# A change to a kernel

A Trainium2 kernel in raw Bass. Each change is traced through the code before it is run; then its result is given, and at the end why.

## The inputs

From the reference program:

~~~python
D_MODEL = 1024
BATCH = 1
SEQ = 256
DEPTH = 2
N_EVEN = (DEPTH + 1) // 2
N_ODD = DEPTH // 2
NORM_EPS = 1e-6
HEAD_DIM = 64
ROPE_DIM = HEAD_DIM // 4
ROPE_THETA = 500000.0
MASK_NEG = -1e30
RWKV_HEADS = 8
RWKV_WIDTH = RWKV_HEADS * HEAD_DIM
RWKV_DECAY_RANK = 32
RWKV_A_RANK = 32
RWKV_GATE_RANK = 96
RWKV_GN_EPS = 64e-5
RWKV_COLS = 3 * RWKV_WIDTH + RWKV_DECAY_RANK + RWKV_A_RANK + RWKV_GATE_RANK
RWKV_SPLITS = [RWKV_WIDTH, 2 * RWKV_WIDTH, 3 * RWKV_WIDTH, 3 * RWKV_WIDTH + RWKV_DECAY_RANK, 3 * RWKV_WIDTH + RWKV_DECAY_RANK + RWKV_A_RANK]
NSA_Q_HEADS = 8
NSA_KV_HEADS = 2
NSA_GROUP = NSA_Q_HEADS // NSA_KV_HEADS
NSA_WIDTH = NSA_Q_HEADS * HEAD_DIM
NSA_KV_WIDTH = NSA_KV_HEADS * HEAD_DIM
NSA_COLS = NSA_WIDTH + 6 * NSA_KV_WIDTH + 3 * NSA_Q_HEADS
NSA_SPLITS = [NSA_WIDTH + i * NSA_KV_WIDTH for i in range(7)]
CMP_BLOCK = 32
CMP_STRIDE = 16
CMP_HIDDEN = 2 * HEAD_DIM
SLC_BLOCK = 64
SLC_TOPN = 16
SLC_Q_CHUNK = 64
WINDOW = 512
WIN_BLOCK = 128
~~~

The reference program's inputs, by name, type and shape:

~~~text
x: float32 [1, 256, 1024]
norm_mix: float32 [2, 1024]
norm_ffn: float32 [2, 1024]
norm_final: float32 [1024]
hyb_w_in: float32 [1, 1024, 3000]
hyb_w_out: float32 [1, 1024, 1024]
rwkv_mu: float32 [1, 1696]
rwkv_w0: float32 [1, 512]
rwkv_w_up: float32 [1, 32, 512]
rwkv_a0: float32 [1, 512]
rwkv_a_up: float32 [1, 32, 512]
rwkv_g_up: float32 [1, 96, 512]
rwkv_k_k: float32 [1, 512]
rwkv_k_a: float32 [1, 512]
rwkv_r_k: float32 [1, 8, 64]
rwkv_gn_w: float32 [1, 512]
rwkv_gn_b: float32 [1, 512]
nsa_pe_k: float32 [1, 32, 64]
nsa_w1_k: float32 [1, 2048, 128]
nsa_b1_k: float32 [1, 128]
nsa_w2_k: float32 [1, 128, 64]
nsa_pe_v: float32 [1, 32, 64]
nsa_w1_v: float32 [1, 2048, 128]
nsa_b1_v: float32 [1, 128]
nsa_w2_v: float32 [1, 128, 64]
ssm_w_in: float32 [1, 1024, 5152]
ssm_conv_w: float32 [1, 4, 3072]
ssm_conv_b: float32 [1, 3072]
ssm_dt_bias: float32 [1, 32]
ssm_a_log: float32 [1, 32]
ssm_d: float32 [1, 32]
ssm_norm_w: float32 [1, 2048]
ssm_w_out: float32 [1, 2048, 1024]
moe_wg: float32 [2, 1024, 4]
moe_bg: float32 [2, 4]
moe_we: float32 [2, 1024, 32]
moe_be: float32 [2, 32]
moe_w_gate: float32 [2, 32, 1024, 512]
moe_w_up: float32 [2, 32, 1024, 512]
moe_w_down: float32 [2, 32, 512, 1024]
~~~

## The kernel

This version passes the check below. Parts that the changes do not touch are left out, as marked.

~~~python
import math
import numpy as np
import concourse.bass as bass
from concourse import mybir
from contextlib import ExitStack
F32 = mybir.dt.float32
F32R = mybir.dt.float32r
U32 = mybir.dt.uint32
I32 = mybir.dt.int32
ALU = mybir.AluOpType
ACT = mybir.ActivationFunctionType
AX = mybir.AxisListType
P = 128
D = 1024
SEQ = 256
HALVES = SEQ // P
KD = D // P
BANK = 512
NEG = -1e30
HEADS, HD = 8, 64
RW = HEADS * HD
# ... lines 22 to 39 left out
CAP, CAP_S = 64, 32
# ... lines 41 to 50 left out
    at, out = 0, {}
# ... lines 52 to 55 left out
CHK = 64
BLK = 32
NCHK = SEQ // CHK
LEVELS = range(1, 6)
# ... lines 60 to 65 left out
FEAT, NFEAT = columns([("mu", 12), ("mu_wa", 1), ("mu_g", 1), ("w0", 4), ("a0", 4), ("k_k", 4),
# ... lines 67 to 71 left out
def shape_tables():
    c = np.zeros((P, NCONST), np.float32)
    def put(name, v):
        at, n = CONST[name]
# ... lines 76 to 97 left out
    tok = i[:, None] + P * np.arange(HALVES)[None, :]
# ... lines 99 to 110 left out
    put("levT", np.tile(lev[:CHK].transpose(2, 1, 0), (2, 1, 1)))
# ... lines 112 to 114 left out
        self.key, self.n, self.new = key, 0, new
    def one(self, mark=None):
        self.n += 1
        if mark is not None:
            assert mark not in self.new, mark
            self.new[mark] = (self.key, self.n)
        return 1
def build(nc, a, known, new):
    ctx = ExitStack()
    sem = lambda name: ctx.enter_context(nc.semaphore(name))
    pe_done, act_done, dve_done, pool_done = sem("pe_done"), sem("act_done"), sem("dve_done"), sem("pool_done")
    sems = {"pe": pe_done, "act": act_done, "dve": dve_done, "pool": pool_done}
    E = {k: Count(k, new) for k in sems}
    PE, AC, DV, PO = E["pe"], E["act"], E["dve"], E["pool"]
    def at(*mark):
        who, n = known.get(mark, ("pe", 1))
        return sems[who], n
    def sb(stack, name, shape, dt=F32):
        return stack.enter_context(nc.sbuf_tensor(name, shape, dt))
    sums = ctx.enter_context(nc.psum_tensor("sums", [P, HALVES, D], F32))
    bank = [ctx.enter_context(nc.psum_tensor(f"bank{i}", [P, BANK], F32)) for i in range(4)]
# ... lines 136 to 139 left out
    def C(name, rows=P):
        o, n = CONST[name]
        return cst[0:rows, o:o + n] if o < SHARED else cst_hyb[0:rows, o - SHARED:o - SHARED + n]
# ... lines 143 to 149 left out
    def take(pe, *job, pool=tuple(range(8))):
        n = turn["n"].get(pool, 0)
        turn["n"][pool] = n + 1
        b = pool[n % len(pool)]
        if turn["last"][b] is not None:
            pe.wait_ge(*at("read", *turn["last"][b]))
        turn["last"][b] = job
        new[("bank",) + job] = ("pe", b)
        return bank[b]
    def bank_of(*job):
        return bank[known.get(("bank",) + job, ("pe", 0))[1]]
    def rep(ap, n, axis=1):
        ap = ap.unsqueeze(axis)
        shape = list(ap.shape)
        shape[axis] = n
        return ap.to_broadcast(shape)
# ... lines 166 to 173 left out
        return (sums if tag in ("mix1", "final") else h)[:, t, :]
# ... lines 175 to 185 left out
    def norm_dve(dve, tag, std, rstd, hg, turns=True):
        def weighted(t):
            dve.wait_ge(*at("h", tag, t))
            nc.vector.tensor_tensor(hg[:, t, :], residual(tag, t), gain[:, :], ALU.mult).then_inc(
                dve_done, DV.one(("hg", tag, t)))
        dve.wait_ge(s_ld["gain"], 16 * (NORMS.index(tag) + 1))
# ... lines 192 to 196 left out
        for t in range(HALVES):
# ... lines 198 to 202 left out
            if turns:
                nc.vector.tensor_scalar(diag[:, t, :], C("ident"), rstd[:, t:t + 1], None, ALU.mult).then_inc(
# ... lines 205 to 208 left out
    def turn_pe(pe, tag, hg, tiles, pool=tuple(range(8))):
# ... lines 210 to 224 left out
    s_ld = {n: sem("ld_" + n) for n in ("x", "small", "gain", "w0", "w1", "w2", "par", "nsaw", "wj", "out", "rw", "ident")}
    loads = {n: 0 for n in s_ld}
    def got(name):
        return s_ld[name], loads[name]
    def load(eng, name, dst, src):
        loads[name] += 16
        eng.dma_start(dst, src).then_inc(s_ld[name], 16)
# ... lines 232 to 276 left out
    gain = Area(moe.at + 4 * 2 * KD * CAP_S)("gain", [P, D])
# ... lines 278 to 293 left out
    def load_chunk(sp, layer, e, c, slot, landed):
        src, half = (moe_srcs[layer][c % 2], c // 2) if c < 4 else (moe_srcs[layer][2], c - 4)
# ... lines 296 to 338 left out
    par = hyb("par", [P, 4 * RW])
# ... lines 340 to 365 left out
    gate = hyb("gate", [P, HALVES, RW])
    uT = hyb("uT", [P, KD, SEQ])
    qk = hyb("qk", [P, HALVES, 2 * HEADS, HD])
    bon = hyb("bon", [P, HALVES, HEADS])
# ... lines 370 to 376 left out
    flat = lambda ap, *dims: ap.rearrange("p " + " ".join(dims) + " -> p (" + " ".join(dims) + ")")
# ... lines 378 to 380 left out
    ar = front[:, 0:2 * D].rearrange("p (c x s) -> p c x s", c=4, x=2)
    vt = front[:, 2 * D:3 * D].rearrange("p (t d) -> p t d", t=HALVES)
    kt = front[:, 3 * D:4 * D].rearrange("p (t d) -> p t d", t=HALVES)
    pre = flat(uT[:, 0:4, :], "k", "t").rearrange("p (t d) -> p t d", t=HALVES)
    SL = HALVES * HEADS
    ring_ = flat(wr[:, :, :, :], "g", "k", "n")
    akr, xr_, wu = (ring_[:, 2 * D * i:2 * D * (i + 1)].rearrange("p (n x s) -> p n x s", n=SL, x=2) for i in range(3))
    lv = ring_[:, 6 * D:8 * D].rearrange("p (b n s) -> p b n s", b=2, n=SL)
    nrb = flat(z[:, :, :], "c", "t")[:, 0:3 * D].rearrange("p (n x s) -> p n x s", n=SL, x=3)
    qkf = flat(qk[:, :, :, :], "t", "n", "d")
    bh, kh = (qkf[:, D * i:D * (i + 1)].rearrange("p (c t) -> p c t", c=4) for i in range(2))
    kk2, rk = exc, dcy
    slots64 = lambda x: flat(x[:, :, :], "c", "t").rearrange("p (n s) -> p n s", n=SL)
    tri, triT, prod = slots64(amt), slots64(kk), slots64(kp)
# ... lines 395 to 397 left out
    S = dd[:, :, :].rearrange("p j (c s) -> p j c s", c=4)
# ... lines 399 to 401 left out
    gn_w, gn_b = par[:, 2 * RW:3 * RW], par[:, 3 * RW:4 * RW]
# ... lines 403 to 415 left out
    UNITS = [(t, br, g) for t in range(HALVES) for br in range(2) for g in range(KV)]
    LAST = LEVELS[-1]
    w_hyb = a["hyb_w_in"][0].rearrange("(k p) n -> p k n", p=P)
    wv_hyb = a["hyb_w_out"][0].rearrange("(k p) n -> p k n", p=P)
    slot = lambda t, e, c: t * HEADS + e * 4 + c
    at64 = lambda q: slice(CHK * q, CHK * q + CHK)
    head = lambda e, c: slice((2 * c + e) * HD, (2 * c + e + 1) * HD)
    chunk = lambda t, q: slice(t * P + CHK * q, t * P + CHK * (q + 1))
    tok = lambda t: slice(t * P, (t + 1) * P)
    with nc.Block(name="hyb", no_gpsimd_drain=True) as block:
        @block.sync
        def _(sp):
# ... lines 428 to 451 left out
            sp.wait_ge(*at("gup", 1))
            load_ahead(sp, 0, 0, hyb_fed)
            sp.wait_ge(*at("vt", 1))
            sp.wait_ge(*at("bt", 1))
            load(sp, "w2", zz[:, :, :].rearrange("p (k c) t -> p k (c t)", k=3), wv_hyb[:, 4:7, :])
            load(sp, "w2", wo_n[3], wv_hyb[:, 7, :])
            sp.wait_ge(*at("wu", 1, 1))
            for k in range(4):
                load(sp, "wj", wo_r[k], wv_hyb[:, k, :])
            sp.wait_ge(*at("attended", 3))
            load_ahead(sp, 0, hyb_fed, hyb_attended)
            sp.wait_ge(*at("qs", 1, 1))
            load_ahead(sp, 0, hyb_attended, hyb_carried)
            sp.wait_ge(*at("turnr", 1))
            load_ahead(sp, 0, hyb_carried, hyb_half)
        @block.vector
        def _(dve):
            V = nc.vector
            def go(ins, *mark):
                ins.then_inc(dve_done, DV.one(mark or None))
            def did(ins, *mark):
                go(ins, *mark)
                dve.wait_ge(dve_done, DV.n)
# ... lines 475 to 534 left out
            dve.wait_ge(s_ld["ident"], 16)
# ... lines 536 to 632 left out
            lev0, levT = C("lev0"), C("levT").rearrange("p (l s) -> p l s", s=CHK)
# ... lines 634 to 640 left out
            go(V.tensor_tensor(tri, tri, rep(C("ident64"), SL), ALU.add), "tri0")
            shifted(NV, 1)
            dve.wait_ge(dve_done, DV.n)
            for t in range(HALVES):
                for e in range(2):
                    dve.wait_ge(*at("bar", t, e))
                    go(V.tensor_tensor(nrb[:, slot(t, e, 0):slot(t, e, 4), 0:2, :],
                                       bank_of("bar", t, e)[:, :].rearrange("p (c x s) -> p c x s", c=4, x=2),
# ... lines 649 to 655 stand in the diff
                    dve.wait_ge(*at("kar", t, e))
# ... lines 657 to 673 stand in the diff
                                           ALU.add), "read", name, l, g)
# ... lines 675 to 707 stand in the diff
            for t in range(HALVES):
                dve.wait_ge(*at("wu", t, 1))
                go(V.tensor_copy(wu[:, slot(t, 1, 0):slot(t, 1, 4), :, :],
                                 bank_of("wu", t, 1)[:, :].rearrange("p (c x s) -> p c x s", c=4, x=2)),
                   "read", "wu", t, 1)
# ... lines 713 to 717 left out
            def maps(j):
                dve.wait_ge(*at("qm", j))
# ... lines 720 to 729 left out
                did(V.tensor_tensor(S[:, j + 1], gs[:, j - 1], rep(scl[:, :, j], HD, 2), ALU.mult), "S", j + 1)
# ... lines 731 to 737 left out
            for t in range(HALVES):
                rows = slice(0, P) if t else slice(CHK, P)
                dve.wait_ge(*at("read", "y", t))
                for e in range(2):
                    dve.wait_ge(*at("qs", t, e))
                    go(V.tensor_tensor(byhead(mixr[rows, t, :])[:, e], byhead(mixr[rows, t, :])[:, e],
                                       bank_of("qs", t, e)[rows, 0:256].rearrange("p (c i) -> p c i", c=4),
                                       ALU.add), "read", "qs", t, e)
                dve.wait_ge(dve_done, DV.n)
                did(V.tensor_reduce(st8[:, t, :], Y[:, t], AX.X, ALU.add))
                did(V.tensor_scalar(st8[:, t, :], st8[:, t, :], 1.0 / HD, None, ALU.mult))
# ... lines 749 to 754 stand in the diff
                did(V.tensor_tensor(Y[:, t], Y[:, t], rep(st8[:, t, :], HD, 2), ALU.mult))
                did(V.tensor_tensor(mixr[:, t, :], mixr[:, t, :], gate[:, t, :], ALU.mult))
                did(V.tensor_tensor(mixr[:, t, :], mixr[:, t, :], pre[:, t, :], ALU.add), "mixr", t)
            for t in range(HALVES):
                for c in range(2):
# ... lines 760 to 765 stand in the diff
            act.wait_ge(*at("consts"))
            warm_table(act, ACT.Sqrt)
            act.wait_ge(s_ld["x"], 16)
            A.copy(junk[:, 0:1], h[:, 0, 0:1]).then_inc(act_done, AC.one())
            new[("h", "mix0", 0)] = new[("h", "mix0", 1)] = ("act", AC.n)
# ... lines 771 to 792 left out
            for t in range(HALVES):
                act.wait_ge(*at("nsa", 0, t))
                A.copy(qk[:, t, 0:HEADS, :], bank_of("nsa", 0, t)[:, :].rearrange("p (n d) -> p n d", d=HD)).then_inc(
# ... lines 796 to 861 left out
            for t in range(HALVES):
                act.wait_ge(*at("gup", t))
                A.copy(gate[:, t, :], bank_of("gup", t)[:, :]).then_inc(act_done, AC.one(("read", "gup", t)))
# ... lines 865 to 877 left out
            def by_slot(name, dst, t):
                act.wait_ge(*at(name, t))
                A.copy(dst[:, slot(t, 0, 0):slot(t, 2, 0), :].rearrange("p (e c) s -> p e c s", e=2),
                       byslot(bank_of(name, t))).then_inc(act_done, AC.one(("read", name, t)))
            def by_token(name, dst, t):
                act.wait_ge(*at(name, t))
# ... lines 884 to 892 stand in the diff
            act.wait_ge(*at("bon"))
            A.copy(bon[:, :, :], bank_of("bon")[:, 0:2 * HEADS].rearrange("p (t n) -> p t n", t=2)).then_inc(
                act_done, AC.one(("read", "bon")))
            act.wait_ge(*at("zz", 11))
            by_slot("bt", nrb[:, :, 2, :], 0)
# ... lines 898 to 927 stand in the diff
                act.wait_ge(*at("wu", t, 0))
                A.copy(wu[:, slot(t, 0, 0):slot(t, 0, 4), :, :],
                       bank_of("wu", t, 0)[:, :].rearrange("p (c x s) -> p c x s", c=4, x=2)).then_inc(
                    act_done, AC.one(("read", "wu", t, 0)))
# ... lines 932 to 944 left out
            for t in range(HALVES):
                act.wait_ge(*at("turnr", t))
                A.copy(srcr[:, :, tok(t)], bank_of("turnr", t)[:, :].rearrange("p (k t) -> p k t", k=4)).then_inc(
                    act_done, AC.one(("read", "turnr", t)))
        @block.tensor
        def _(pe):
            T = nc.tensor
            left, right = (0, 1, 2, 3), (4, 5, 6, 7)
            inner, held = (0, 1, 2), (3,)
            ident = C("ident")
# ... lines 955 to 974 left out
            def turned(job, cols, pool):
                b = take(pe, *job, pool=pool)
                for n, x in enumerate(cols):
                    i = T.transpose(b[:, n * P:(n + 1) * P], x, ident)
                i.then_inc(pe_done, PE.one(job))
            turn_pe(pe, "mix0", u, KD)
            pe.wait_ge(s_ld["ident"], 16)
# ... lines 982 to 1004 left out
            bs = [take(pe, "hid", "part", x, pool=left) for x in range(2)]
# ... lines 1006 to 1025 left out
            pe.wait_ge(*got("par"))
# ... lines 1027 to 1055 left out
            def scores(i):
                t, br, g = UNITS[i]
                w = P * (t + 1)
                bs = [take(pe, "s", i, e, pool=left if i < 2 else inner) for e in range(2)]
# ... lines 1060 to 1070 left out
            def attended(pair):
                t, br, _ = UNITS[2 * pair]
# ... lines 1073 to 1100 left out
            bs = [take(pe, "sc", e, pool=left) for e in range(2)]
# ... lines 1102 to 1109 left out
            for t in range(HALVES):
                b = take(pe, "gup", t, pool=right)
                T.matmul(b[:, :], lo3[0:G_RANK, 1, tok(t)], g_up, start=True, stop=True).then_inc(
# ... lines 1113 to 1123 left out
            def against(name, left_):
                for t in range(HALVES):
                    bs = [take(pe, name, t, e, pool=right) for e in range(2)]
# ... lines 1127 to 1135 left out
            bs = [take(pe, "nn", e, pool=right) for e in range(2)]
            for t in range(HALVES):
                for c in range(4):
                    for e in range(2):
                        for q in range(2):
                            i = T.matmul(bs[e][at64(q), (t * 4 + c) * CHK:(t * 4 + c + 1) * CHK],
                                         ar[at64(e), c, 0, chunk(t, q)], bh[at64(e), c, chunk(t, q)],
                                         start=True, stop=True)
                            if t == 1 and c == 3 and q == 1:
                                i.then_inc(pe_done, PE.one(("nn", e)))
            by_channels(5, NV, 1)
# ... lines 1147 to 1152 stand in the diff
                for c in range(4):
                    i = T.matmul(b[:, t * HEADS + 2 * c:t * HEADS + 2 * c + 2], rk[:, c, tok(t)], rkw[:, c, :],
                                 start=True, stop=True)
            i.then_inc(pe_done, PE.one(("bon",)))
# ... lines 1157 to 1227 stand in the diff
            scores(7)
# ... lines 1229 to 1261 stand in the diff
                    for c in range(4):
                        for q in range(2):
                            o = b[at64(q), head(e, c)]
                            T.matmul(o, nrb[at64(q), slot(t, e, c), 1, :], wu[at64(q), slot(t, e, c), 1, :],
                                     start=True, stop=False)
                            i = T.matmul(o, akr[at64(q), slot(t, e, c), 1, :], vt[at64(q), t, head(e, c)],
                                         start=False, stop=True)
                i.then_inc(pe_done, PE.one(("y", t)))
            def carried(j, bs, last):
# ... lines 1271 to 1277 left out
            def step(j):
                pe.wait_ge(*at("S", j))
                pe.wait_ge(*at("mt", j))
                b = take(pe, "ms", j, pool=right)
                for c in range(4):
                    for e in range(2):
                        i = T.matmul(b[at64(e), c * HD:(c + 1) * HD], mt[at64(e), j - 1, c, :], S[at64(e), j, c, :],
                                     start=True, stop=True)
                i.then_inc(pe_done, PE.one(("ms", j)))
# ... lines 1287 to 1300 stand in the diff
            step(1)
            pe.wait_ge(*at("qt", 1))
            carried(1, [take(pe, "qs", 0, e, pool=right) for e in range(2)], True)
            within(1)
            step(2)
            pe.wait_ge(*at("qt", 2))
            pe.wait_ge(*at("qt", 3))
            late = [take(pe, "qs", 1, e, pool=right) for e in range(2)]
# ... lines 1309 to 1340 left out
    class Pass:
        def __init__(self, name):
            self.s = {k: sem(f"{name}_{k}") for k in EVENTS}
# ... lines 1344 to 1346 left out
    def experts(layer, then):
# ... lines 1348 to 1369 left out
        def router_pe(pe):
# ... lines 1371 to 1396 left out
            T.matmul(b[:, EXPERTS:2 * EXPERTS], C("ones"), hit[:, 0, :], start=False, stop=True).then_inc(
# ... lines 1398 to 1402 left out
        def router_dve(dve):
            V = nc.vector
            def go(ins, *mark):
                ins.then_inc(dve_done, DV.one(mark or None))
            def did(ins, *mark):
                go(ins, *mark)
                dve.wait_ge(dve_done, DV.n)
# ... lines 1410 to 1449 left out
        def weights_dve(dve):
            V = nc.vector
            def go(ins):
                ins.then_inc(dve_done, DV.one())
# ... lines 1454 to 1459 left out
        def counts_dve(dve):
            V = nc.vector
            def did(ins):
                ins.then_inc(dve_done, DV.one())
                dve.wait_ge(dve_done, DV.n)
# ... lines 1465 to 1498 left out
        def over_sync(sp, ps, b0, tau):
            for s in range(OVER):
# ... lines 1501 to 1503 left out
                for c in range(CHUNKS):
                    if s >= OVER_RING:
                        sp.wait_ge(ps.s["used"], USES * (b0 + s - OVER_RING) + FREED[c])
                    slot = over_slot(s, c)
# ... lines 1508 to 1510 left out
        def act_pass(act, ps, b0, p0, plan, opens=False):
            S = ps.s
            def evict_x(half, gathered, taken, t, small):
                act.wait_ge(S[gathered], p0 + t + 1)
                dst, n = (xg_s, CAP_S) if small else (xg, CAP)
# ... lines 1516 to 1518 left out
            def evict_fixed(half, t):
                act.wait_ge(S[("ga", "gb")[half]], p0 + t + 1)
                nc.scalar.copy(xg_f[:, 2 * t:2 * t + 2, 4 * half:4 * half + 4, :].rearrange("p x k s -> p k x s"),
                               bank[(SIDE_BANK, TURN_BANK)[half]][:, :].rearrange("p (k x s) -> p k x s", k=4, x=FIXED)[
                                   :, :, 2 * t:2 * t + 2, :]).then_inc(S[("xa", "xb")[half]], 1)
# ... lines 1524 to 1531 left out
            def run(t):
                small, next_small, first, last = pair_of(plan, t)
                n, to = (CAP_S, sg_s) if small else (CAP, sg[:, :, :])
                for odd in range(2):
# ... lines 1536 to 1539 left out
                    act.wait_ge(S["turned"], b0 + e + 1)
# ... lines 1541 to 1547 left out
        def dve_pass(dve, ps, b0, p0, plan, table, s0, sorts, rank):
            S = ps.s
            V = nc.vector
            def did(ins):
                ins.then_inc(dve_done, DV.one())
                dve.wait_ge(dve_done, DV.n)
            def select(ids, small):
                to, slots = (sel_s, C("slots_s")[:, 0:CAP_S]) if small else (sel, C("slots")[:, 0:CAP])
# ... lines 1556 to 1598 left out
                V.tensor_copy(tiles_i[:, :], tiles_f[:, :]).then_inc(S["tiles"], 1)
                dve.wait_ge(S["tiles"], layer + 1)
# ... lines 1601 to 1632 left out
        def pe_pass(pe, ps, b0, p0, plan, piece, opens, closes):
# ... lines 1634 to 1666 left out
            def project(odd, t, at_piece):
                for k in range(KD):
                    for m in range(2):
                        slot, landed, n = at_piece(2 * (k // 4) + m)
# ... lines 1671 to 1678 left out
            def project_s(odd, t, at_piece, between=None):
                for half in range(2):
# ... lines 1681 to 1683 left out
                    for kk in range(2):
                        for part in range(2):
                            k = 2 * part + kk
                            for m in range(2):
                                slot, landed, n = at_piece(2 * half + m)
# ... lines 1689 to 1697 left out
            def turned(small):
                for j in range(4):
                    if small:
                        i = T.matmul(bank[TURN_BANK][:, j * CAP:(j + 1) * CAP], gus[:, j, :], C("ident64"), start=True,
                                     stop=True)
                    else:
                        i = T.transpose(bank[TURN_BANK][:, j * P:(j + 1) * P], gus[:, j, :], C("ident"))
                i.then_inc(S["turned"], 1)
            def down(at_piece):
                for c in (4, 5):
                    slot, landed, count_ = at_piece(c)
# ... lines 1709 to 1716 left out
            def down_s(at_piece):
                for half in range(2):
                    slot, landed, count_ = at_piece(4 + half)
# ... lines 1720 to 1785 left out
        with nc.Block(name="experts" + tag, no_gpsimd_drain=True) as block:
            @block.sync
            def _(sp):
                def body(tau):
                    over_sync(sp, ov, (tau - 1) * OVER, tau)
                router_sync(sp)
                main_sync(sp, main_pass, base, NSLOT, 2 * CUT * CHUNKS)
                sp.wait_ge(main_pass.s["tiles"], layer + 1)
                more(sp, body)
                main_sync(sp, main_pass, base, 2 * CUT * CHUNKS, NCHUNK)
                then(sp, base)
            @block.scalar
            def _(act):
                def body(tau):
                    act.wait_ge(ov.s["shift"], tau)
                    act_pass(act, ov, (tau - 1) * OVER, (tau - 1) * (OVER // 2), OVER_PLAN)
                router_act(act)
                act_pass(act, main_pass, base, base2, FIRST_PLAN, True)
                act.wait_ge(main_pass.s["tiles"], layer + 1)
                more(act, body)
                act_pass(act, main_pass, cut, cut2, LAST_PLAN)
                warm_table(act, ACT.Sqrt)
                act.wait_ge(main_pass.s["sc"], done)
            @block.vector
            def _(dve):
                def body(tau):
                    dve.wait_ge(main_pass.s["sc"], cut)
                    nc.vector.tensor_copy(over[:, :], over[:, :]).then_inc(ov.s["shift"], 1)
                    dve_pass(dve, ov, (tau - 1) * OVER, (tau - 1) * (OVER // 2), OVER_PLAN, ranked, 0,
                             False, later)
                    dve.wait_ge(ov.s["sc"], tau * OVER)
                    nc.vector.tensor_scalar(later[:, :, :], later[:, :, :], float(CAP), None, ALU.subtract).then_inc(
                        ov.s["caps"], 1)
                    dve.wait_ge(ov.s["caps"], tau)
                router_dve(dve)
                dve_pass(dve, main_pass, base, base2, FIRST_PLAN, seq, 0, True, rank)
                more(dve, body)
                dve_pass(dve, main_pass, cut, cut2, LAST_PLAN, seq, 2 * CUT, False, rank)
                dve.wait_ge(main_pass.s["sc"], done)
            @block.tensor
            def _(pe):
                def body(tau):
                    def piece(s, c):
                        slot = over_slot(s, c)
                        return slot, raw_over[layer][slot - OVER_SLOT], ((tau - 1) * (OVER // OVER_RING) + s // OVER_RING + 1) * 16
                    pe.wait_ge(ov.s["shift"], tau)
                    pe_pass(pe, ov, (tau - 1) * OVER, (tau - 1) * (OVER // 2), OVER_PLAN, piece, False, False)
                router_pe(pe)
                pe_pass(pe, main_pass, base, base2, FIRST_PLAN, lambda s, c: main_piece(layer, s, c), True, False)
                pe.wait_ge(main_pass.s["tiles"], layer + 1)
                more(pe, body)
                pe_pass(pe, main_pass, cut, cut2, LAST_PLAN, lambda s, c: main_piece(layer, 2 * CUT + s, c), False, True)
# ... lines 1838 to 1876 left out
    XJ = [(GB, 0), (GB, 1), (GC, 0), (GC, 1)] + [(g, j) for g in range(4) for j in range(2)]
# ... lines 1878 to 1905 left out
    with nc.Block(name="ssm", no_gpsimd_drain=True) as block:
        @block.sync
        def _(sp):
            load_router(sp, 1)
            load_gain(sp, "ffn1")
            sp.wait_ge(*at("mgroup", 0))
            load_group(sp, 3)
            sp.wait_ge(*at("read", "csT"))
            sp.dma_start(a["heads"][:, :], csT[:, :]).then_inc(rows_out, 16)
            sp.wait_ge(*at("mgroup", 1))
            load_group(sp, 4)
            sp.wait_ge(rows_out, 16)
            load_rows(sp, 0)
            load_rows(sp, 1)
            for n in range(5, len(MG)):
                sp.wait_ge(*at("mgroup", n - 3))
                load_group(sp, n)
                load_rows(sp, n - 3)
            def load_out(g):
                load(sp, ("wj", "par")[g % 2], wo2[g % 2][:, :, :], wv_ssm[:, 4 * g:4 * g + 4, :])
            load_out(0)
            load_out(1)
            for n in range(len(MG) - 3, len(MG)):
                if n == len(MG) - 2:
                    load_rows(sp, 7)
                sp.wait_ge(*at("mgroup", n))
                load_ahead(sp, 1, 2 * (n % 3), 2 * (n % 3) + 2)
            load_ahead(sp, 1, 6, mam_projected)
            sp.wait_ge(*at("ssmy", MH // 2 - 1))
            load_ahead(sp, 1, mam_projected, mam_scanned)
            sp.wait_ge(*at("joined", 0))
            load_out(2)
            sp.wait_ge(*at("gated", GROUPS - 1))
            load_ahead(sp, 1, mam_scanned, mam_gated)
            sp.wait_ge(*at("joined", 1))
            load_out(3)
            sp.wait_ge(*at("joined", 2))
            load_ahead(sp, 1, mam_gated, mam_joined)
            sp.wait_ge(*at("join", "ssm", 1, 1))
            load_ahead(sp, 1, mam_joined, mam_left)
        @block.gpsimd
        def _(pool):
            G = nc.gpsimd
            pool.wait_ge(*at("dtok"))
            def scaled(g):
                if g >= 2:
                    pool.wait_ge(*at("used", 4 * g - 5))
                for t in range(HALVES):
                    pool.wait_ge(*at("read", "xt", g, t))
                    G.tensor_tensor(xdt[:, g % 2, t].rearrange("p (n i) -> p n i", i=HD),
                                    xt[:, g % 2, t].rearrange("p (n i) -> p n i", i=HD),
                                    rep(dtv[:, t, g * HPG:(g + 1) * HPG], HD, 2), ALU.mult).then_inc(
                        pool_done, PO.one(("xdt", g, t)))
            def squares_added(g):
                pool.wait_ge(*at("square", g))
                G.tensor_tensor(sq2[:, 0:2, :], sq2[:, 0:2, :], sq2[:, 2:4, :], ALU.add).then_inc(pool_done, PO.one())
                pool.wait_ge(pool_done, PO.n)
                G.tensor_tensor(sq2[:, 0, :], sq2[:, 0, :], sq2[:, 1, :], ALU.add).then_inc(
                    pool_done, PO.one(("added", g)))
            scaled(0)
            scaled(1)
            scaled(2)
            squares_added(0)
            scaled(3)
            squares_added(1)
            squares_added(2)
        @block.vector
        def _(dve):
            V = nc.vector
            def go(ins, *mark):
                ins.then_inc(dve_done, DV.one(mark or None))
            def did(ins, *mark):
                go(ins, *mark)
                dve.wait_ge(dve_done, DV.n)
            def conv(h):
                G, j = XJ[h]
                dve.wait_ge(*at("read", "xbc", G, j))
# ... lines 1983 to 2029 left out
                go(V.tensor_copy(h[:, t, :], sums[:, t, :]), "read", "sums", t)
# ... lines 2031 to 2113 left out
        def _(act):
            A = nc.scalar
            def columns_read(h):
                G, j = XJ[h]
                act.wait_ge(*at("xbc", G, j))
                if h >= 4:
                    act.wait_ge(*at("conv", 4 * XJ[h - 4][0] + 2 * XJ[h - 4][1] + 1))
                A.copy(xr[:, h % 4, :, 3:SEQ + 3], bank_of("xbc", G, j)[:, :].rearrange(
                    "p (c t) -> p c t", c=2)).then_inc(act_done, AC.one(("read", "xbc", G, j)))
# ... lines 2123 to 2225 left out
        def _(pe):
# ... lines 2227 to 2292 left out
            T.matmul(b[:, MH:2 * MH], C("upto"), ad[:, 1, :], start=False, stop=True).then_inc(
# ... lines 2294 to 2348 left out
            def joined(g):
                pe.wait_ge(*at("yn", 4 * g + 3))
                pe.wait_ge(s_ld[("wj", "par")[g % 2]], ring0[("wj", "par")[g % 2]] + 16 * (g // 2 + 1))
# ... lines 2352 to 2367 left out
    with ExitStack() as fin:
# ... lines 2369 to 2372 left out
        with nc.Block(name="final", no_gpsimd_drain=True) as block:
            @block.sync
            def _(sp):
                for t in range(HALVES):
                    sp.wait_ge(*at("u", "final", t))
                    load(sp, "out", a["out"][0, t * P:(t + 1) * P, :], o_f[:, t, :])
                sp.wait_ge(*got("out"))
            @block.scalar
            def _(act):
                norm_act(act, "final", junk_f, ss_f, std_f)
            @block.vector
            def _(dve):
                norm_dve(dve, "final", std_f, rstd_f, o_f, False)
# ... lines 2386 to 2430 left out
        at, _ = FEAT[f"rb{i}"]
# ... lines 2432 to 2439 left out
        new = {}
# ... lines 2441 to 2444 left out
~~~

## The check

Each version is built for the chip and then run in the instruction-level simulator with its race detector on. The run must end, and the outputs must be finite and agree with the reference within bounds. A version can fail by a data race, a semaphore race, a deadlock, NaN or inf, wrong values, a read of memory that it has not written, or a refusal by the build. The simulator fills memory that was never written with NaN and refuses most reads of bytes that still belong to an earlier tile. The race detector takes semaphore waits and drains, with what follows from them, as order. Queue order serves between TensorE's matmuls and transposes, except in the row-tile case below; on another engine it does not order a compute instruction's write after an earlier compute instruction's read, whatever the distance. It also counts as data races, when nothing orders them, two engines on one PSUM bank and 32-partition quadrant, reads included; two matmuls from different row tiles of one tiling mode into one bank and quadrant; and two Pool instructions in which different Q7 cores both read or both write the same 16 partitions, the cores being counted from each operand's start partition. A wait on an engine's compute instruction covers its earlier compute instructions. Most reads of SBUF or PSUM bytes last written under another tensor's name are refused, padding included.

## Change 1, to the kernel above

~~~diff
--- before.py
+++ after.py
@@ -649,7 +649,10 @@
                                        rep(pair, 4), ALU.mult), "read", "bar", t, e)
             dve.wait_ge(dve_done, DV.n)
             go(V.tensor_tensor(lv[:, 1], nrb[:, :, 0, :], rep(levT[:, 1], SL), ALU.mult), "lvl", 1)
-            did(V.tensor_tensor(triT, nrb[:, :, 0, :], rep(levT[:, 0], SL), ALU.mult))
+            go(V.tensor_tensor(triT[:, 0:HEADS, :], nrb[:, 0:HEADS, 0, :], rep(levT[:, 0], HEADS), ALU.mult))
+            dve.wait_ge(*at("crossed"))
+            did(V.tensor_tensor(triT[:, HEADS:SL, :], bank_of("crossed")[:, :].rearrange("p (n s) -> p n s", s=CHK),
+                                rep(levT[:, 0], HEADS), ALU.mult), "read", "crossed")
             go(V.tensor_tensor(triT, triT, rep(C("ident64"), SL), ALU.add), "triT0")
             for t in range(HALVES):
                 for e in range(2):
@@ -657,17 +660,11 @@
                     go(V.tensor_tensor(akr[:, slot(t, e, 0):slot(t, e, 4), :, :],
                                        bank_of("kar", t, e)[:, :].rearrange("p (c x s) -> p c x s", c=4, x=2),
                                        rep(pair, 4), ALU.mult), "read", "kar", t, e)
-            heads_ = lambda ap: ap.rearrange("p t (n i) -> p (t n) i", i=HD)
-            def masked(l):
-                if l > 1:
-                    dve.wait_ge(*at("prod", l - 1, 1))
-                go(V.tensor_tensor(lv[:, (l + 1) % 2], nrb[:, :, 0, :], rep(levT[:, l + 1], SL), ALU.mult),
-                   "lvl", l + 1)
             def grown(l):
-                for g in range(2):
-                    for name, dst in (("dT", tri), ("dTT", triT)):
-                        if name == "dT" and l == LAST:
-                            continue
+                for name, dst in (("dT", tri), ("dTT", triT)):
+                    if name == "dT" and l == LAST:
+                        continue
+                    for g in range(2):
                         dve.wait_ge(*at(name, l, g))
                         sl = dst[:, HEADS * g:HEADS * g + HEADS, :]
                         go(V.tensor_tensor(sl, bank_of(name, l, g)[:, :].rearrange("p (c s) -> p c s", s=CHK), sl,
@@ -675,33 +672,20 @@
                 dve.wait_ge(dve_done, DV.n)
             weighted(1)
             scores(2)
-            masked(1)
             compressed_turned(0)
             weighted(2)
             grown(1)
             scores(3)
-            masked(2)
-            dve.wait_ge(*at("read", "bon"))
-            dve.wait_ge(*at("read", "vt", 1))
-            go(V.tensor_tensor(heads_(pre), heads_(vt), rep(bon[:, :, :].rearrange("p t n -> p (t n)"), HD, 2),
-                               ALU.mult))
             weighted(3)
             grown(2)
             scores(4)
-            masked(3)
-            dve.wait_ge(*got("par"))
-            go(V.tensor_tensor(pre, pre, rep(gn_b, HALVES), ALU.add))
             compressed_turned(1)
             weighted(4)
             grown(3)
             scores(5)
-            masked(4)
-            dve.wait_ge(*at("read", "gup", 1))
-            go(V.tensor_tensor(pre, pre, gate[:, :, :], ALU.mult))
             weighted(5)
             grown(4)
             scores(6)
-            go(V.tensor_tensor(gate[:, :, :], gate[:, :, :], rep(gn_w, HALVES), ALU.mult))
             weighted(6)
             grown(5)
             scores(7)
@@ -749,6 +733,7 @@
                 did(V.tensor_tensor(Y[:, t], Y[:, t], rep(st8[:, t, :], HD, 2), ALU.subtract))
                 did(V.tensor_tensor(gsq[:, t], Y[:, t], Y[:, t], ALU.mult))
                 did(V.tensor_reduce(st8[:, t, :], gsq[:, t], AX.X, ALU.add), "gnsum", t)
+            dve.wait_ge(*at("gain"))
             for t in range(HALVES):
                 dve.wait_ge(*at("gnsqrt", t))
                 did(V.reciprocal(st8[:, t, :], st8[:, t, :]))
@@ -760,6 +745,31 @@
                     dve.wait_ge(*at("join", "hyb", t, c))
                     go(V.tensor_tensor(h[:, t, c * BANK:(c + 1) * BANK], bank_of("join", "hyb", t, c)[:, :],
                                        h[:, t, c * BANK:(c + 1) * BANK], ALU.add), "read", "join", "hyb", t, c)
+        @block.gpsimd
+        def _(pool):
+            G = nc.gpsimd
+            levT = C("levT").rearrange("p (l s) -> p l s", s=CHK)
+            def go(ins, *mark):
+                ins.then_inc(pool_done, PO.one(mark or None))
+            def masked(l):
+                pool.wait_ge(*(at("prod", l - 1, 1) if l > 1 else at("lvl", 1)))
+                go(G.tensor_tensor(lv[:, (l + 1) % 2], nrb[:, :, 0, :], rep(levT[:, l + 1], SL), ALU.mult), "lvl", l + 1)
+            masked(1)
+            pool.wait_ge(*at("read", "bon"))
+            pool.wait_ge(*at("read", "vt", 1))
+            heads_ = lambda ap: ap.rearrange("p t (n i) -> p (t n) i", i=HD)
+            go(G.tensor_tensor(heads_(pre), heads_(vt), rep(bon[:, :, :].rearrange("p t n -> p (t n)"), HD, 2), ALU.mult))
+            masked(2)
+            pool.wait_ge(*got("par"))
+            pool.wait_ge(pool_done, PO.n)
+            go(G.tensor_tensor(pre, pre, rep(gn_b, HALVES), ALU.add))
+            masked(3)
+            pool.wait_ge(*at("read", "gup", 1))
+            pool.wait_ge(pool_done, PO.n)
+            go(G.tensor_tensor(pre, pre, gate[:, :, :], ALU.mult))
+            masked(4)
+            pool.wait_ge(pool_done, PO.n)
+            go(G.tensor_tensor(gate[:, :, :], gate[:, :, :], rep(gn_w, HALVES), ALU.mult), "gain")
         @block.scalar
         def _(act):
             A = nc.scalar
@@ -884,9 +894,9 @@
                 A.copy(dst[:, t, :], bank_of(name, t)[:, :]).then_inc(act_done, AC.one(("read", name, t)))
             def products_read(l):
                 for g in range(2):
-                    act.wait_ge(*at("prod", l, g))
+                    act.wait_ge(*at("prod", l, 1))
                     if l > 1:
-                        act.wait_ge(*at("dTT", l - 1, g))
+                        act.wait_ge(*at("dTT", l - 1, 1))
                     A.copy(prod[:, HEADS * g:HEADS * g + HEADS, :],
                            bank_of("prod", l, g)[:, :].rearrange("p (c s) -> p c s", s=CHK)).then_inc(
                         act_done, AC.one(("read", "prod", l, g)))
@@ -898,30 +908,30 @@
             by_slot("bt", nrb[:, :, 2, :], 1)
             by_slot("at", xr_[:, :, 0, :], 0)
             by_slot("at", xr_[:, :, 0, :], 1)
+            products_read(1)
             weights_read(1)
-            products_read(1)
             by_token("vt", vt, 0)
             by_token("vt", vt, 1)
             exps(2)
+            products_read(2)
             weights_read(2)
-            products_read(2)
             exps(3)
             by_token("kt", kt, 0)
             by_token("kt", kt, 1)
+            products_read(3)
             weights_read(3)
-            products_read(3)
             exps(4)
             for t in range(HALVES):
                 act.wait_ge(*at("akv", t))
                 A.copy(xr_[:, slot(t, 0, 0):slot(t, 2, 0), 1, :],
                        bank_of("akv", t)[:, :].rearrange("p (n i) -> p n i", i=HD)).then_inc(
                     act_done, AC.one(("read", "akv", t)))
+            products_read(4)
             attention_read(0)
             weights_read(4)
-            products_read(4)
             exps(5)
+            products_read(5)
             weights_read(5)
-            products_read(5)
             exps(6)
             weights_read(6)
             for t in range(HALVES):
@@ -1147,6 +1157,13 @@
             weights_turned(0)
             pe.wait_ge(*at("rt"))
             against("bar", bh)
+            b = take(pe, "crossed", pool=right)
+            for c in range(4):
+                for e in range(2):
+                    for q in range(2):
+                        i = T.matmul(b[at64(1 - q), (4 * e + c) * CHK:(4 * e + c + 1) * CHK],
+                                     bh[at64(e), c, chunk(1, q)], ar[at64(e), c, 0, chunk(1, q)], start=True, stop=True)
+            i.then_inc(pe_done, PE.one(("crossed",)))
             pe.wait_ge(*at("rk"))
             b = take(pe, "bon", pool=right)
             for t in range(HALVES):
@@ -1157,71 +1174,84 @@
             against("kar", kh)
             for t in range(HALVES):
                 turned(("bt", t), [bh[:, c, tok(t)] for c in range(4)], right)
-            for t in range(HALVES):
-                turned(("at", t), [ar[:, c, 0, tok(t)] for c in range(4)], right)
-            def squares(b, g, left_, right_):
-                for s in range(HEADS):
+            turned(("at", 0), [ar[:, c, 0, tok(0)] for c in range(4)], right)
+            b = take(pe, "at", 1, pool=right)
+            for c in range(4):
+                for q in range(2):
+                    i = T.matmul(b[at64(1 - q), c * P:(c + 1) * P], ar[:, c, 0, chunk(1, q)], ident, start=True,
+                                 stop=True)
+            i.then_inc(pe_done, PE.one(("at", 1)))
+            def squares(bs, left_, right_, source, to):
+                for n in range(HEADS):
                     for q in range(2):
-                        i = T.matmul(b[at64(q), s * CHK:(s + 1) * CHK], left_[at64(q), HEADS * g + s, :],
-                                     right_[at64(q), HEADS * g + s, :], start=True, stop=True)
+                        for g in bs:
+                            i = T.matmul(bs[g][at64(to(g, q)), n * CHK:(n + 1) * CHK],
+                                         left_[at64(source(g, q)), HEADS * g + n, :],
+                                         right_[at64(source(g, q)), HEADS * g + n, :], start=True, stop=True)
                 return i
+            straight = lambda g, q: q
+            crossed = lambda g, q: q if g == 0 else 1 - q
             def products(l):
                 pe.wait_ge(*at("lvl", l))
                 if l == 1:
                     pe.wait_ge(*at("triT0"))
+                else:
+                    pe.wait_ge(*at("read", "dT", l - 1, 1))
+                bs = {g: take(pe, "prod", l, g, pool=right) for g in range(2)}
+                squares(bs, lv[:, l % 2], tri, straight, crossed).then_inc(pe_done, PE.one(("prod", l, 1)))
+                new[("prod", l, 0)] = new[("prod", l, 1)]
+            def grown(l):
+                pe.wait_ge(*at("read", "prod", l, 1))
+                if l > 1:
+                    pe.wait_ge(*at("read", "dTT", l - 1, 1))
+                if l < LAST:
+                    bs = {g: take(pe, "dT", l, g, pool=right) for g in range(2)}
+                    squares(bs, triT, prod, crossed, straight).then_inc(pe_done, PE.one(("dT", l, 1)))
+                    new[("dT", l, 0)] = new[("dT", l, 1)]
                 for g in range(2):
-                    if l > 1:
-                        pe.wait_ge(*at("read", "dTT", l - 1, g))
-                    squares(take(pe, "prod", l, g, pool=right), g, lv[:, l % 2], tri).then_inc(
-                        pe_done, PE.one(("prod", l, g)))
-            def grown(l):
-                for g in range(2):
-                    pe.wait_ge(*at("read", "prod", l, g))
-                    for name, left_, right_ in (("dT", triT, prod), ("dTT", prod, triT)):
-                        if name == "dT" and l == LAST:
-                            continue
-                        squares(take(pe, name, l, g, pool=right), g, left_, right_).then_inc(
-                            pe_done, PE.one((name, l, g)))
+                    squares({g: take(pe, "dTT", l, g, pool=right)}, prod, triT, crossed, crossed).then_inc(
+                        pe_done, PE.one(("dTT", l, g)))
+            products(1)
             weights_turned(1)
             scores(2)
-            products(1)
             pe.wait_ge(*at("zz", 11))
             for t in range(HALVES):
                 turned(("vt", t), [v4[:, c, tok(t)] for c in range(4)], right)
             compressed_turned(0)
             grown(1)
+            products(2)
             attended(0)
             weights_turned(2)
             scores(3)
-            products(2)
             compressed_out(0)
             for t in range(HALVES):
                 turned(("kt", t), [kh[:, c, tok(t)] for c in range(4)], right)
             grown(2)
+            products(3)
             weights_turned(3)
             scores(4)
-            products(3)
             pe.wait_ge(*at("read", "vt", 1))
             pe.wait_ge(*at("read", "kar", 1, 1))
-            for t in range(HALVES):
-                b = take(pe, "akv", t, pool=right)
-                for e in range(2):
-                    for c in range(4):
-                        for q in range(2):
-                            i = T.matmul(b[at64(q), (4 * e + c) * HD:(4 * e + c + 1) * HD],
+            bs = [take(pe, "akv", t, pool=right) for t in range(HALVES)]
+            for e in range(2):
+                for c in range(4):
+                    for q in range(2):
+                        for t in range(HALVES):
+                            i = T.matmul(bs[t][at64(crossed(t, q)), (4 * e + c) * HD:(4 * e + c + 1) * HD],
                                          akr[at64(q), slot(t, e, c), 0, :], vt[at64(q), t, head(e, c)],
                                          start=True, stop=True)
-                i.then_inc(pe_done, PE.one(("akv", t)))
+            i.then_inc(pe_done, PE.one(("akv", 1)))
+            new[("akv", 0)] = new[("akv", 1)]
             compressed_turned(1)
             grown(3)
+            products(4)
             attended(1)
             weights_turned(4)
             scores(5)
-            products(4)
             grown(4)
+            products(5)
             weights_turned(5)
             scores(6)
-            products(5)
             grown(5)
             attended(2)
             weights_turned(6)
@@ -1229,33 +1259,31 @@
             compressed_out(1)
             pe.wait_ge(*at("read", "akv", 1))
             pe.wait_ge(*at("read", "at", 1))
-            for t in range(HALVES):
-                pe.wait_ge(*at("read", "dTT", LAST, t))
-                for e in range(2):
-                    b = take(pe, "wu", t, e, pool=right)
-                    for c in range(4):
-                        for q in range(2):
-                            i = T.matmul(b[at64(q), 2 * c * CHK:2 * (c + 1) * CHK], triT[at64(q), slot(t, e, c), :],
-                                         flat(xr_[at64(q), slot(t, e, c), :, :], "x", "s"), start=True, stop=True)
-                    i.then_inc(pe_done, PE.one(("wu", t, e)))
-            def gains(j):
+            pe.wait_ge(*at("read", "dTT", LAST, 1))
+            for e in range(2):
+                bs = [take(pe, "wu", t, e, pool=right) for t in range(HALVES)]
+                for c in range(4):
+                    for q in range(2):
+                        for t in range(HALVES):
+                            half = at64(crossed(t, q))
+                            i = T.matmul(bs[t][at64(q), 2 * c * CHK:2 * (c + 1) * CHK], triT[half, slot(t, e, c), :],
+                                         flat(xr_[half, slot(t, e, c), :, :], "x", "s"), start=True, stop=True)
+                i.then_inc(pe_done, PE.one(("wu", 1, e)))
+                new[("wu", 0, e)] = new[("wu", 1, e)]
+            def gains_queries(j):
                 t, q = j // 2, j % 2
-                b = take(pe, "g", j, pool=right)
+                t2, q2 = (j + 1) // 2, (j + 1) % 2
+                b, b2 = take(pe, "g", j, pool=right), take(pe, "qm", j + 1, pool=right)
                 for c in range(4):
                     for e in range(2):
                         o = b[at64(e), c * HD:(c + 1) * HD]
                         T.matmul(o, nrb[at64(q), slot(t, e, c), 2, :], wu[at64(q), slot(t, e, c), 1, :], start=True,
                                  stop=False)
+                        T.matmul(b2[at64(e), 2 * c * CHK:2 * (c + 1) * CHK], wu[at64(q2), slot(t2, e, c), 0, :],
+                                 flat(nrb[at64(q2), slot(t2, e, c), 1:3, :], "x", "s"), start=True, stop=True)
                         i = T.matmul(o, kt[at64(q), t, head(e, c)], vt[at64(q), t, head(e, c)], start=False, stop=True)
                 i.then_inc(pe_done, PE.one(("g", j)))
-            def queries(j):
-                t, q = j // 2, j % 2
-                b = take(pe, "qm", j, pool=right)
-                for c in range(4):
-                    for e in range(2):
-                        i = T.matmul(b[at64(e), 2 * c * CHK:2 * (c + 1) * CHK], wu[at64(q), slot(t, e, c), 0, :],
-                                     flat(nrb[at64(q), slot(t, e, c), 1:3, :], "x", "s"), start=True, stop=True)
-                i.then_inc(pe_done, PE.one(("qm", j)))
+                new[("qm", j + 1)] = new[("g", j)]
             def within(t):
                 b = take(pe, "y", t, pool=right)
                 for e in range(2):
@@ -1287,14 +1315,11 @@
             pe.wait_ge(*at("read", "kt", 1))
             pe.wait_ge(*at("read", "wu", 0, 0))
             pe.wait_ge(*at("read", "wu", 0, 1))
-            gains(0)
-            queries(1)
-            gains(1)
+            gains_queries(0)
             pe.wait_ge(*at("read", "wu", 1, 0))
             pe.wait_ge(*at("read", "wu", 1, 1))
-            gains(2)
-            queries(2)
-            queries(3)
+            gains_queries(1)
+            gains_queries(2)
             weights_turned(7)
             within(0)
             attended(3)
~~~

### Trace

1. The hunks, in order.
 - DVE, triT: slots 0–7 still come from `nrb`, slots 8–15 now from a new PSUM bank "crossed"; new wait and new mark "read","crossed".
 - DVE, `masked` removed; `grown` loops name outside g.
 - DVE, the masked(1..4), `pre` and `gate` products are removed, with their waits on "bon", "vt", "par", "gup"; a wait on "gain" is added before the group-norm tail.
 - New GpSimd body with those products, on `lv`, `pre`, `gate`.
 - ACT: `products_read` waits on g=1 marks and moves ahead of `weights_read`.
 - PE: new "crossed" matmuls; "at",1 by identity matmul; `squares` interleaves two g banks with crossed halves; akv, wu, g and qm are interleaved.

2. DVE triT layout. Can slots 8–15 hold swapped halves consistently? `slot(1,e,c)` = 8+4e+c, and the crossed bank's columns are `(4 * e + c) * CHK`, so column block n is slot 8+n. Chunk q lands on partitions `at64(1 - q)`. `levT` is built with `np.tile(..., (2, 1, 1))`, alike on both 64-partition halves, so the swap does not alter the mask. The bank lacks the `pair` factor that `nrb` carries; whether `levT` level 0 contains it stands in lines left out. No verdict rests on that.

3. The `squares` layouts. products: source straight, destination crossed. For g=1, q=0, rows 0–63 of `lv` and `tri` give partitions 64–127 of the prod bank; q=1 gives 0–63. ACT copies without moving partitions, so `prod` is swapped for g=1. dT: `triT`, `prod` at crossed halves, output straight: g=1, q=0 reads rows 64–127 and writes 0–63, adding to the straight `tri`. dTT: crossed in and out, adding to the crossed `triT`. The orientations agree for l=1, a middle l=3 and LAST=5, where dT is skipped.

4. Row tiles in `squares`. Does one bank quadrant receive two row tiles? For g=0, rows q go to half q; for g=1, rows q go to half 1−q, and each g has its own bank. So each bank half gets a single row tile. In akv, `crossed(t, q)` with bank `bs[t]` does the same. In wu, t=1 takes rows `at64(1-q)` into half q in its own bank. Each closes on the per-bank one-to-one map.

5. gains_queries(0): j=0, t=0, q=0; t2=0, q2=1. Bank b is written from rows 0–63 only (`nrb[at64(q)]`, then `kt[at64(q)]`), bank b2 from rows 64–127 only. For j=1, q=1, t2=1, q2=0; for j=2, t=1, q=0, q2=1. Each bank has one row tile throughout. The "qm" mark aliases "g" j, incremented on the last matmul; matmuls complete in program order by the Trainium skill's tensor-engine page, so the alias covers both banks.

6. Aliased marks "prod",l,0, "dT",l,0, "akv",0 and "wu",0,e all point to a later increment on pe_done, so their waiters wait longer, never less. ACT's wait `at("dTT", l - 1, 1)` precedes rewriting `prod`, which dT and dTT of l−1 read; that wait covers both.

7. The "crossed" bank itself. `b = take(pe, "crossed", pool=right)` gives a single bank. The loop is c, e, q:
 - c=0, e=0, q=0: operands `bh[at64(0), ...]`, rows 0–63; output partitions 64–127, columns 0–63.
 - c=0, e=0, q=1: rows 0–63; output partitions 0–63, columns 0–63.
 - c=0, e=1, q=0: rows 64–127; output partitions 64–127, columns 256–319.
 - c=0, e=1, q=1: rows 64–127; output partitions 0–63, columns 256–319.
 - c=2 repeats this at columns 128 and 384; c=3, e=1, q=1 ends at columns 448–511.
 Is it harmless that the columns are disjoint? The PSUM page of the Trainium skill states that different row tiles may not access one bank at the same time, and that two TensorE writes from different row tiles of one tiling mode into one bank and quadrant raise the collision. Here e=0 and e=1 are different row tiles of the same 64-row mode, and both write quadrants 2–3 and 0–1 of one bank.

8. Does anything order e=0 against e=1? No wait stands inside the loop; the only increment is after the last matmul. The check states that queue order does not serve across row tiles. By contrast "nn" allots `bs = [take(pe, "nn", e, ...) for e in range(2)]`, a bank for each e, with rows `at64(e)`, and `against` likewise takes a bank per e. In "ms", rows `at64(e)` go to partitions `at64(e)`, so the tiles keep separate halves. The new loop alone mixes two row tiles in a half. This is a conflict on every schedule.

9. "at",1: `ar[:, c, 0, chunk(1, q)]` takes all 128 partitions, with M=64 to half 1−q. One full row tile; no row-tile conflict. Token halves end up swapped, as `xr_` slots 8–15 need with `xr_[half]`; akv,1 is swapped too, so x=0 and x=1 agree.

10. GpSimd. Operands `lv`, `nrb`, `pre`, `gate`, `vt`, `bon`, `par` are all SBUF, so the no-PSUM rule holds. `masked(1)` waits on "lvl",1, a DVE mark later than the `nrb` writes of x=0. It writes `lv[:, 0]`; masked(2) writes `lv[:, 1]` after "prod",1,1. In-place `pre` updates have `pool.wait_ge(pool_done, PO.n)` between them. The `gate` multiply follows a pool wait after masked(4), and DVE waits for "gain", which as a later instruction on the engine covers `pre`. All operands span from partition 0, so no Q7 cores cross.

11. Slot rotation: "crossed" adds one turn of `right`; the DVE reads it before "kar", matching PE issue order, so no waiting cycle shows there. products(2) waits for "read","dT",1,1, which DVE does in grown(1) without needing products(2). No cycle is seen in the printed order.

12. Weighing: the Pool, alias and layout questions close on printed lines. The crossed bank, with both e row tiles writing the same quadrants and nothing ordering them, is certain and comes early in the tensor stream, ahead of any value comparison. The forecast is a data race of the PSUM bank kind.

Verdict before the run: it fails with a data race (chance of passing: 5 in 100).

### Result

The version failed with a data race.

~~~text
PsumBankConflict: PSUM bank conflict (core 0): PE WRITE(sums) and the earlier PE WRITE(sums) both use PSUM bank 3, partitions 64-95, and nothing orders them: the earlier instruction is PE instruction #379 and engine PE is only synchronized with PE instructions through #360. PSUM collision: two Tensor Engine matmuls from different row tiles (stationary operands at SBUF partitions 0 and 64, tiling mode 64x64) write the same PSUM bank quadrant (partitions 64-127 and 64-127) without ordering. The PE array runs different row tiles of one tiling mode concurrently; on trn2 this is NRT error 1004 (PSUM_COLLISION) at 4 or more fp32 columns per matmul and silently wrong sums at 1-2 columns.
Prior Instruction I-1361 :  PE Matmult wait:S[dve_done]>=97 out=[dt.float32@sums_set+132608:[[2048, 64], [1, 64]]] in=[dt.float32@front_126_set+128:[[4096, 64], [1, 64]], dt.float32@qk_138_set+128:[[2048, 64], [1, 64]]] start_tensor_calc=True stop_tensor_calc=True tile_size=(64, 64) tile_position=(0, 64) 
Current Instruction I-1363 :  PE Matmult out=[dt.float32@sums_set+132864:[[2048, 64], [1, 64]]] in=[dt.float32@front_126_set+262272:[[4096, 64], [1, 64]], dt.float32@qk_138_set+131200:[[2048, 64], [1, 64]]] start_tensor_calc=True stop_tensor_calc=True tile_size=(64, 64) tile_position=(64, 64) 
~~~

## Trying a fix

Step 7, with step 8 on the missing order, found this fault. Instructions I-1361 and I-1363 are c=0, q=0 with e=0 and e=1: tile positions (0, 64) and (64, 64), columns 256 apart, partitions 64-127 of bank 3. The two row tiles need a completion wait between them.

~~~diff
--- before.py
+++ after.py
@@ -1159,6 +1159,9 @@
             against("bar", bh)
             b = take(pe, "crossed", pool=right)
-            for c in range(4):
-                for e in range(2):
+            for e in range(2):
+                if e:
+                    i.then_inc(pe_done, PE.one())
+                    pe.wait_ge(pe_done, PE.n)
+                for c in range(4):
                     for q in range(2):
                         i = T.matmul(b[at64(1 - q), (4 * e + c) * CHK:(4 * e + c + 1) * CHK],
~~~

All eight e=0 matmuls finish before the first e=1 matmul starts, so no quadrant sees two row tiles at once. Columns, the DVE read and the bank rotation stay as they were. The wait needs only earlier PE work, so it closes no cycle. What remains is a second fault hidden behind the early stop, chiefly the factor `pair` missing from "crossed", or a Pool or ACT ordering resting on left-out lines. Chance of passing: 83 in 100.

The patched version failed with a data race.

~~~text
RaceCondition: Single-core race (core 0)
WRITE(raw_51) without proper synchronization with prior op READ(par_108) which is Pool instruction #13, but this WRITE is only synchronized with Pool instructions through #12. The current op is SDMA packets on HWDGE queue of SP (qSPDynamicHW) engines 0,1,2,3,4,5,6,7,8,9,10,11,12,13,14,15 (#33 on engine 0).
Prior Instruction I-653 :  PL TensorTensor wait:S[pool_done]>=7 out=[dt.float32@gate_136_set:[[1024, 128], [1, 1024]]] in=[dt.float32@gate_136_set:[[1024, 128], [1, 1024]], dt.float32@par_108_set+1024:[[2048, 128], [0, 2], [1, 512]]] op=AluOpType.mult  update:S[pool_done]++1
[cut]
~~~

### A second try, on top of the first

The PSUM conflict is gone, so the first fault is cured and one it hid now shows. Pool instruction #13 is the product of `gate` with `gn_w`, marked "gain", after `pool_done` 7; `gn_w` lies in `par`. The change moved this read from DVE, whose reads the PE waits covered. The SP write to raw_51 follows Pool only through #12, `masked(4)`, whose "lvl" 5 reaches SP through products on PE. "gain" reaches PE only by way of `mixr` and "turnr". So the load is likely the `load_ahead` after "attended", 3 or "qs", 1, 1; the message is cut there. SP must wait for "gain" before the first of these, which covers both and all earlier Pool reads.

~~~diff
--- before.py
+++ after.py
@@ -460,4 +460,5 @@
                 load(sp, "wj", wo_r[k], wv_hyb[:, k, :])
             sp.wait_ge(*at("attended", 3))
+            sp.wait_ge(*at("gain"))
             load_ahead(sp, 0, hyb_fed, hyb_attended)
             sp.wait_ge(*at("qs", 1, 1))
~~~

The wait orders Pool #13 before both later `load_ahead` calls, wherever raw_51 falls among them. It closes no cycle: "gain" needs `masked(4)`, hence "prod", 3, the `gup` copy and the `par` load, none of which needs an SP load issued after "attended", 3. The remaining risk is a further race on memory whose left-out reuse was ordered by the old DVE products, or a wrong value in the swapped halves. Chance of passing: 79 in 100.

The patched version passed the check.

The run confirms that both reported conflicts are gone in the simulator; the patched version was not run on a chip. Both patches cure by real order and give up the overlap of the two row tiles and earlier `load_ahead` issue. The last forecast's "both later `load_ahead` calls" is wrong: three follow the wait. Which one writes raw_51 was guessed from left-out lines, so "SP must wait" before the first is unproven; before the second might suffice.

## Why change 1 failed

The deciding rule stands in the check and on the Trainium skill's PSUM page: different row tiles of one mode may not write one bank and quadrant unordered, and disjoint columns do not help. Before the change, slots 8–15 of `triT` came from `nrb`, so this loop did not exist. For such a pair on trn2 that page reports a hardware error at four or more fp32 columns per matmul, and these matmuls write 64; the failing version was not run on a chip.

The second fault has its own rule: a load that overwrites a buffer must be ordered after every earlier reader of it, on whichever engine. While the DVE did the sum with `gn_b` and the product with `gn_w`, their place in the DVE stream, ahead of `weighted(6)`, presumably ordered the reads before the attention work that the sync engine waits for; the bodies of `weighted` and `attended` are left out. Moved to the Pool, the last product had a mark that only the DVE tail waited for. A wait for an earlier Pool mark covers nothing issued after it.

The trace in hindsight. Steps 7 and 8 decided the first fault. Step 12 is false in "the Pool, alias and layout questions close on printed lines": step 2 itself left the missing `pair` factor to unprinted lines, and the second run found a race on a Pool read. Step 10 tested the Pool's accesses and the DVE's wait on "gain", not whether a sync-engine `load_ahead` may overwrite memory the Pool still reads; its destinations are left out. Step 8's "The new loop alone mixes two row tiles in a half" goes beyond the printed lines, since the matmuls of `against`, `scores` and `carried` are left out; the last pass bears it out only in that no other unordered pair was reported. Step 4's "for g=1, rows q go to half 1−q" is false for dTT, where source and destination are both crossed and rows q go to half q; its conclusion of one row tile for each bank half still holds. The pass of the patched version, which keeps `squares` and the crossed halves, settles the layout and row-tile doubts of steps 2 to 5 for the simulator only.

To carry over. When matmuls that use only some of the 128 rows are added, map each one's stationary start partition against its bank and output quadrants: two row tiles of one tiling mode that write one bank quadrant with no completion wait or explicit drain between them collide even at disjoint columns, with queue order no protection. When a read moves to another engine, check again what orders it before each later overwrite of its buffer.
